# A change to a kernel

A Trainium2 kernel in Tile. Each change is traced through the code before it is run; then its result is given, and at the end why.

## The inputs

From the reference program:

~~~python
D_MODEL = 2048
BATCH = 1
SEQ = 256
DEPTH = 1
DEC_BATCH = 8
DEC_SEQ = 4
PAST_LEN = 2048
PAGE_SIZE = 128
MIX_WIDTH = D_MODEL
GLA_WIDTH = MIX_WIDTH // 2
HGRN_WIDTH = MIX_WIDTH - GLA_WIDTH
GLA_HEADS = 4
GLA_DK = GLA_WIDTH // 2 // GLA_HEADS
GLA_DV = GLA_WIDTH // GLA_HEADS
GLA_RANK = 16
GLA_TAU = 16.0
HGRN_EXPAND = 128
HGRN_HEADS = HGRN_WIDTH // HGRN_EXPAND
HGRN_DI = HGRN_WIDTH // HGRN_HEADS
D_FF = ((8 * D_MODEL // 3 + 255) // 256) * 256
CHUNK = 64
EPS = 1e-6
IN_SIZES = (GLA_HEADS * GLA_DK,
            GLA_HEADS * GLA_DK,
            GLA_WIDTH,
            GLA_RANK,
            GLA_WIDTH,
            HGRN_HEADS * HGRN_EXPAND,
            HGRN_HEADS * HGRN_EXPAND,
            HGRN_WIDTH,
            HGRN_WIDTH)
IN_WIDTH = sum(IN_SIZES)
kernel_name = "hymba_gla_hgrn2_macaron_step"
_drawn_inputs = setup_inputs
def setup_inputs(seed: int = 0) -> dict:
    key = jax.random.key(seed)
    ks = jax.random.split(key, 16)
    f32 = jnp.float32
    def nrm(k, shape, scale):
        return jax.random.normal(k, shape, f32) * scale
    return {
        "x_prompt": nrm(ks[0], (BATCH, SEQ, D_MODEL), 1.0),
        "x_sample": nrm(ks[1], (DEC_BATCH, DEC_SEQ, D_MODEL), 1.0),
        "state_gla": nrm(ks[2], (DEPTH, DEC_BATCH, GLA_HEADS, GLA_DK, GLA_DV), 1.0),
        "state_hgrn": nrm(ks[3], (DEPTH, DEC_BATCH, HGRN_HEADS, HGRN_EXPAND, HGRN_DI), 1.0),
        "norm_gains": 1.0 + nrm(ks[4], (DEPTH, 6, D_MODEL), 0.02),
        "ffn1_w_in": nrm(ks[5], (DEPTH, D_MODEL, 2 * D_FF), D_MODEL ** -0.5),
        "ffn1_w_out": nrm(ks[6], (DEPTH, D_FF, D_MODEL), D_FF ** -0.5),
        "ffn2_w_in": nrm(ks[7], (DEPTH, D_MODEL, 2 * D_FF), D_MODEL ** -0.5),
        "ffn2_w_out": nrm(ks[8], (DEPTH, D_FF, D_MODEL), D_FF ** -0.5),
        "mix_w_in": nrm(ks[9], (DEPTH, D_MODEL, IN_WIDTH), D_MODEL ** -0.5),
        "gla_w_gate_up": nrm(ks[10], (DEPTH, GLA_RANK, GLA_HEADS * GLA_DK), GLA_RANK ** -0.5),
        "gla_b_gate": nrm(ks[11], (DEPTH, GLA_HEADS * GLA_DK), 0.01),
        "gla_norm": 1.0 + nrm(ks[12], (DEPTH, GLA_DV), 0.02),
        "hgrn_gamma": nrm(ks[13], (DEPTH, HGRN_HEADS * HGRN_EXPAND), 0.1),
        "hgrn_norm": 1.0 + nrm(ks[14], (DEPTH, HGRN_DI), 0.02),
        "mix_w_out": nrm(ks[15], (DEPTH, MIX_WIDTH, D_MODEL), MIX_WIDTH ** -0.5),
    }
def setup_inputs(seed=0):
    import zlib
    import numpy as np
    out = dict(_drawn_inputs(seed))
    spreads = {}
    factors = {'gla_b_gate': 8.0, 'gla_norm': 5.893, 'hgrn_norm': 5.808}
    for name, (base, spread) in spreads.items():
        noise = np.random.default_rng([zlib.crc32(name.encode()), seed]).standard_normal(out[name].shape)
        drawn = base * np.exp(spread * noise) if base else spread * noise
        out[name] = __import__('jax').numpy.asarray(drawn.astype(out[name].dtype))
    for name, factor in factors.items():
        out[name] = (out[name] * factor).astype(out[name].dtype)
    return out
~~~

## The kernel

This version passes the check below. Parts that the changes do not touch are left out, as marked.

~~~python
import math
from contextlib import ExitStack
import concourse.bass as bass
import concourse.tile as tile
from concourse import mybir
from concourse.masks import make_identity
from concourse._compat import with_exitstack
F32 = mybir.dt.float32
F32R = mybir.dt.float32r
U8 = mybir.dt.uint8
AF = mybir.ActivationFunctionType
ALU = mybir.AluOpType
PSUM = bass.MemoryType.PSUM
P = 128
TP = 256
TS = 32
T = TP + TS
NB = 8
ST = 4
D = 2048
KT = D // P
DFF = 5632
CH = 512
NCH = DFF // CH
EPS = 1e-6
LEVELS = 8
QSCALE = 128.0 ** -0.5
RAW_BUFS = 3
HL_BUFS = 4
SCAN_LAG = 4
X_EARLY = 12
class Weights:
    def __init__(self, tc, rawp, hlp):
        self.tc, self.nc, self.rawp, self.hlp = tc, tc.nc, rawp, hlp
        self.srcs, self.raws, self.parts = [], {}, {}
        self.loaded = self.split = self.used = 0
        self.extra, self.extra_units = None, ()
        self.behind = None
    def begin_extra(self, pool, units):
        self.extra, self.extra_units = pool, units
    def add(self, src):
        self.srcs.append(src)
    def load(self):
        i, src = self.loaded, self.srcs[self.loaded]
        raw = self.rawp.tile([P, 1024], F32, name=f"raw{i}", tag="raw")
        if isinstance(src, list):
            for c, part in src:
                w = part.shape[2]
                self.nc.sync.dma_start(raw.rearrange("p (a b) -> p a b", b=512)[:, :, c:c + w], part)
        else:
            self.nc.sync.dma_start(raw.rearrange("p (a b) -> p a b", b=src.shape[2]), src)
        self.raws[i] = raw
        self.loaded += 1
    def fill(self):
        while self.loaded < min(len(self.srcs), self.split + RAW_BUFS):
            self.load()
    def part(self):
        for _ in self.pieces(1):
            pass
    def pieces(self, n):
        i = self.split
        raw = self.raws.pop(i)
        pool = self.extra if i in self.extra_units else self.hlp
        h = pool.tile([P, 1024], F32R, name=f"wh{i}", tag="wh")
        l = pool.tile([P, 1024], F32R, name=f"wl{i}", tag="wl")
        self.parts[i] = (h, l)
        self.split += 1
        for c in range(0, 1024, 1024 // n):
            c = slice(c, c + 1024 // n)
            i1 = self.nc.scalar.activation(h[:, c], raw[:, c], AF.Copy).ins
            i2 = self.nc.vector.tensor_tensor(l[:, c], raw[:, c], h[:, c].bitcast(F32), op=ALU.subtract).ins
            yield i1, i2
    def room(self):
        more = self.split in self.extra_units
        held = sum((i in self.extra_units) == more for i in range(self.used, self.split))
        return held < (2 if more else HL_BUFS)
    def ahead(self, most=99):
        if self.behind is not None:
            ins, self.behind = self.behind, None
            with self.tc.issue_after(ins):
                self.ahead(most)
            return
        self.fill()
        while self.split < len(self.srcs) and self.room() and most:
            self.part()
            self.fill()
            most -= 1
    def next(self):
        if self.used >= self.split:
            self.ahead()
        p = self.parts.pop(self.used)
        self.used += 1
        return p
@with_exitstack
def trunk_kernel(ctx, tc, x_prompt, x_sample, state_gla, state_hgrn, norm_gains, f1_in, f1_out, f2_in, f2_out,
# ... lines 96 to 98 left out
    V, S, G, PE = nc.vector, nc.scalar, nc.gpsimd, nc.tensor
    const = ctx.enter_context(tc.tile_pool(name="const", bufs=1))
    xpool = ctx.enter_context(tc.tile_pool(name="xpool", bufs=1))
    rawp = ctx.enter_context(tc.tile_pool(name="rawp", bufs=RAW_BUFS))
    hlp = ctx.enter_context(tc.tile_pool(name="hlp", bufs=HL_BUFS))
    mmp = ctx.enter_context(tc.tile_pool(name="mmp", bufs=5, space=PSUM))
    aux = ctx.enter_context(tc.tile_pool(name="aux", bufs=3, space=PSUM))
    sqp = ctx.enter_context(tc.tile_pool(name="sqp", bufs=2))
    colp = ctx.enter_context(tc.tile_pool(name="colp", bufs=2))
    tables = {AF.Exp: "natural_log_exp_and_others", AF.Ln: "natural_log_exp_and_others",
              AF.Sqrt: "sqrt_and_others", AF.Silu: "silu_and_others"}
    cur = {"set": None, "load": None, "users": []}
    def order(ins, before):
        tc.add_manual_dep(ins, before.name, mybir.DependencyInfo(mybir.DependencyClass.NoSync,
                                                                 mybir.DependencyReason.DATA), reason="act table")
    def act_set(func):
        if cur["set"] != tables[func]:
            ins = S.preload_act_table_set(tables[func]).ins
            for u in cur["users"]:
                order(ins, u)
            cur.update(set=tables[func], load=ins, users=[])
    def act(out, in_, func, **kw):
        act_set(func)
        ins = S.activation(out, in_, func, **kw).ins
        order(ins, cur["load"])
        cur["users"].append(ins)
        return ins
    def mmtile(name):
        return mmp.tile([P, 512], F32, name=name, tag="mm")
    def auxtile(name):
        return aux.tile([P, 512], F32, name=name, tag="aux")
    W = Weights(tc, rawp, hlp)
    def block_units(w, col, k0, nk, width=512):
        per = 1024 // width
        for k in range(k0, k0 + nk, per):
            W.add(w[k * P:(k + per) * P, col:col + width].rearrange("(k p) c -> p k c", p=P))
    def pair_units(w, col0, col1, nk):
        for k in range(0, nk, 2):
            W.add([(256 * i, w[k * P:(k + 2) * P, c:c + 256].rearrange("(k p) c -> p k c", p=P))
                   for i, c in enumerate((col0, col1))])
    def ffn_ops():
        ops = [("in", 0, 1)]
        for c in range(1, NCH - 1):
            ops += [("in", c, 1), ("out", c - 1, 1)]
        return ops + [("in", NCH - 1, 1), ("out", NCH - 2, 2)]
    def ffn_units(w_in, w_out):
        for kind, c, n in ffn_ops():
            if kind == "in":
                block_units(w_in, c * CH, 0, KT)
                block_units(w_in, DFF + c * CH, 0, KT)
            else:
                for o in range(4):
                    block_units(w_out, o * 512, 4 * c, 4 * n)
    HORDER = [("hfq", 0), ("hi", 0), ("hfq", 1), ("hi", 1), ("hfq", 2), ("hfq", 3)]
    def wider(n):
        return {i for i in range(n - 44, n + 4) if i // 2 % 3 == (n + 2) // 2 % 3}
    ffn_units(f1_in[0], f1_out[0])
    mixer_start = len(W.srcs)
    mi = mix_in[0]
    for g in range(2):
# ... lines 159 to 167 left out
    for o in range(4):
        block_units(mix_out[0], o * 512, 0, KT)
    ffn2_start = len(W.srcs)
    ffn_units(f2_in[0], f2_out[0])
    ident = const.tile([P, P], F32, name="ident")
    make_identity(nc, ident)
    onesD = const.tile([P, P], F32, name="onesD")
    G.memset(onesD, 1.0 / D)
    epst = const.tile([P, 1], F32, name="epst")
    G.memset(epst, EPS)
    gate = const.tile([P, 3], F32, name="gate")
    prm = const.tile([P, 111], F32, name="prm")
    hg1 = const.tile([P, 2 * KT], F32, name="hg1")
    lb = const.tile([P, 8], F32, name="lb")
    omlb = const.tile([P, 8], F32, name="omlb")
    AHEAD = 4
    UPDATED = 8
    EARLY = 4
    x = [xpool.tile([P, T], F32, name=f"x{k}") for k in range(KT)]
    y = [xpool.tile([P, T], F32, name=f"y{k}") for k in range(KT)]
    xh = [xpool.tile([P, T], F32R, name=f"xh{k}") for k in range(KT)]
    xl = [xpool.tile([P, T], F32R, name=f"xl{k}") for k in range(KT)]
    rt = xpool.tile([P, T], F32, name="rt")
    rp = xpool.tile([P, T], F32, name="rp")
    acc = xpool.tile([P, T], F32, name="acc")
    def gain(i, k):
        return prm[:, i * KT + k:i * KT + k + 1]
    def split_to(parts, src, col):
        i1 = S.activation(parts[0], src, AF.Copy, scale=col).ins
        i2 = V.scalar_tensor_tensor(parts[1], src, col, parts[0].bitcast(F32), op0=ALU.mult, op1=ALU.subtract).ins
        return i1, i2
    def split_x(gi, k):
        return split_to((xh[k], xl[k]), x[k], gain(gi, k))
    first = ExitStack()
    ldp = first.enter_context(tc.tile_pool(name="ld", bufs=4, side="right"))
    stage = ldp.tile([96, P], F32, name="stage", bufs=1)
    stage2 = ldp.tile([P, P], F32, name="stage2", bufs=1)
    G.memset(stage2, 0.0)
    S.dma_start(stage, norm_gains.rearrange("o g (k p) -> (o g k) p", p=P))
    G.dma_start(stage2[0:4, :], gla_b.rearrange("o (k p) -> (o k) p", p=P))
    G.dma_start(stage2[4:12, :], hgrn_gamma.rearrange("o (k p) -> (o k) p", p=P))
    G.dma_start(stage2[12:14, :], gla_norm.rearrange("o (k p) -> (o k) p", p=P))
    G.dma_start(stage2[14:15, :], hgrn_norm)
    xins = []
    for s in range(4):
        xin = ldp.tile([P, 3, 512], F32, name=f"xin{s}", tag="xin")
        V.memset(xin[:, 2, :], 0.0)
        nc.sync.dma_start(xin[:, 0:2, :], x_prompt[0, :, s * 512:(s + 1) * 512].rearrange("(t p) c -> p t c", p=P))
        nc.sync.dma_start(xin[0:TS, 2, :], x_sample[:, :, s * 512:(s + 1) * 512].rearrange("b t c -> (b t) c"))
        xins.append(xin)
        if s < RAW_BUFS:
            W.load()
    tp = auxtile("tp_prm")
    PE.transpose(tp[:, 0:96], stage, ident[0:96, 0:96])
    V.tensor_copy(prm[:, 0:96], tp[:, 0:96])
    def x_tile(k):
        s, c = k // 4, slice(k % 4 * P, (k % 4 + 1) * P)
        tp = auxtile(f"tp_x{k}")
        for t in range(2):
            PE.transpose(tp[:, t * P:(t + 1) * P], xins[s][:, t, c], ident)
        PE.transpose(tp[:, TP:TP + P], xins[s][:, 2, c], ident)
        if k % 2:
            S.activation(x[k], tp[:, 0:T], AF.Copy)
        else:
            V.tensor_copy(x[k], tp[:, 0:T])
        return split_x(0, k)
    pin = ()
    for k in range(AHEAD):
        if k % 2 == 0:
            unit = W.pieces(2)
        for part in (lambda: x_tile(k), lambda: next(unit)):
            with ExitStack() as es:
                for i in pin:
                    es.enter_context(tc.issue_after(i))
                pin = part()
        if k % 2 == 1:
            W.fill()
    def prm2():
        tp = auxtile("tp_prm2")
        PE.transpose(tp[:, 0:P], stage2, ident)
        V.tensor_copy(prm[:, 96:111], tp[:, 0:15])
    V.tensor_scalar(hg1[:, 0:KT], prm[:, 16:32], 0.5, None, op0=ALU.mult)
    V.tensor_scalar(hg1[:, KT:], prm[:, 80:96], 0.5, None, op0=ALU.mult)
    def lower_bounds():
        gam = prm[:, 100:108]
        V.tensor_tensor(lb, gam, gam, op=ALU.max)
        V.tensor_tensor(lb, gam, lb, op=ALU.subtract)
        act(lb, lb, AF.Exp)
        V.reciprocal(omlb, lb)
        V.tensor_tensor(omlb, lb, omlb, op=ALU.mult)
        V.tensor_tensor(lb, omlb, omlb, op=ALU.subtract)
        V.tensor_scalar(omlb, lb, -1.0, 1.0, op0=ALU.mult, op1=ALU.add)
    def sq_add(src, k, pool=0, late=KT, n=KT):
        sq = acc if k == 0 else sqp.tile([P, T], F32, name="sq", tag="sq")
        if k < late:
            ins = S.activation(sq, src, AF.Square).ins
        else:
            ins = V.tensor_tensor(sq, src, src, op=ALU.mult).ins
        if 0 < k < n:
            (G if k < pool else V).tensor_tensor(acc, acc, sq, op=ALU.add)
        return sq, ins
    def mean_cols(ms, parts, c0, c1, start):
        for i, part in enumerate(parts):
            for t, toks in enumerate(part):
                ins = PE.matmul(ms[:, c0 + t:c0 + t + 1], toks, onesD[:, 0:1], start=start and i + t == 0,
                                stop=i == len(parts) - 1, skip_group_check=True).ins
        rc = colp.tile([P, c1 - c0], F32, name="rc", tag="rc")
        act(rc, ms[:, c0:c1], AF.Sqrt, bias=epst)
        V.reciprocal(rc, rc)
        return rc, ins
    def spread(rc, name):
        ps = auxtile(name)
        for t in range(3):
            eye = ident if t < 2 else ident[:, P - TS:P]
            PE.matmul(ps[:, t * P:min(t * P + P, T)], rc[:, t:t + 1].broadcast_to([P, P]), eye, start=t == 0,
                      stop=True, skip_group_check=True)
        return ps
    def rstd(dst, parts, name):
        ms = auxtile(name)
        for i, part in enumerate(parts):
            PE.matmul(ms[:, 0:T], onesD, part, start=i == 0, stop=i == len(parts) - 1)
        act(dst, ms[:, 0:T], AF.Sqrt, bias=epst)
        return V.reciprocal(dst, dst).ins
    class PreNorm:
        def __init__(self, name, update, ahead):
            self.name, self.update, self.ahead, self.late = name, update, ahead, []
        def tick0(self, k):
            if k + self.ahead < KT:
                self.split = self.update(k + self.ahead)
        def tick1(self, k):
            if k < 8:
                with tc.issue_after(self.split[0]), tc.issue_after(self.split[1]):
                    for j in (2 * k, 2 * k + 1):
                        sq_add(x[j], j)
            if k == 9:
                ins = rstd(rt, (acc,), self.name)
                behind = [G.memset(gate[:, 0:1], 0.0).ins, V.tensor_copy(gate[:, 1:2], epst).ins,
                          S.activation(gate[:, 2:3], epst, AF.Copy).ins]
                with ExitStack() as es:
                    for i in behind:
                        order(i, ins)
                        es.enter_context(tc.issue_after(i))
                    for f in self.late:
                        f()
    class Fill:
        def __init__(self, pool, name, gains, gnext):
            self.gnext, self.name = gnext, name
            self.gains = pool.tile([P, EARLY], F32, name=f"{name}g")
            V.tensor_tensor(self.gains, gains[:, 0:EARLY], prm[:, gnext * KT:gnext * KT + EARLY], op=ALU.mult)
            self.tiles = [[[pool.tile([P, T], F32R, name=f"{name}{n}{p}{k}") for p in "hl"] for k in range(EARLY)]
                          for n in "xy"]
        def old(self):
            for k in range(EARLY):
                split_to(self.tiles[0][k], x[k], gain(self.gnext, k))
        def new(self, k):
            if k < EARLY:
                split_to(self.tiles[1][k], y[k], self.gains[:, k:k + 1])
        def products(self, mm, ps):
            self.ps = auxtile(self.name)
            n = 0
            for dst, parts in ((ps, self.tiles[0]), (self.ps[:, 0:T], self.tiles[1])):
                for k in range(EARLY):
                    for ready in mm(dst, k, parts[k], dst is not ps and k == EARLY - 1):
                        with ExitStack() as es:
                            if n >= 2:
                                es.enter_context(tc.issue_after(self.mean))
                            ready()
                        n += 1
                        if n == 8:
                            self.go()
        def scaled(self):
            self.sum = sqp.tile([P, T], F32, name="fsum", tag="pn")
            S.activation(self.sum, self.ps[:, 0:T], AF.Copy)
            V.tensor_tensor(self.sum, self.sum, self.scale[:, 0:T], op=ALU.mult)
        def total(self, ps):
            V.tensor_tensor(self.sum, self.sum, ps, op=ALU.add)
            return self.sum
    def post_norm(gcol, gnext, lasts, name, fill):
        parts = [[sq[:, c:c + P] for c in (0, P, T - P)] for sq in (acc, *(sq for sq, _ in lasts))]
        rc, fill.mean = mean_cols(auxtile(name), parts, 0, 3, True)
        with tc.issue_after(lasts[-1][1]):
            W.ahead(1)
        def update(k):
            V.tensor_tensor(y[k], y[k], fill.scale[:, 0:T], op=ALU.mult)
            ins = V.scalar_tensor_tensor(x[k], y[k], gcol(k), x[k], op0=ALU.mult, op1=ALU.add).ins
            return *split_x(gnext, k), ins
        def go():
            fill.scale = spread(rc, name + "s")
            for k in range(UPDATED):
                with ExitStack() as es:
                    if k == 1:
                        es.enter_context(tc.issue_after(ins[2]))
                    ins = update(k)
                if k == AHEAD:
                    W.behind = ins[0]
        fill.go = go
        return update
    def block(name, nk, rhs, evac, width=512, tick=None, tail=1, hold=False, most=99, fill=None):
        nf, per = width // P, 1024 // width
        nu = nk // per
        ps = [mmtile(f"{name}_{f}") for f in range(nf)]
        ws = [W.next() for _ in range(EARLY // per)] if fill else []
        def mm3(dst, w, f, k, parts, start, stop):
            c = (k % per) * width + f * P
            yield lambda: PE.matmul(dst, w[0][:, c:c + P], parts[0], start=start, stop=False)
            yield lambda: PE.matmul(dst, w[0][:, c:c + P], parts[1], start=False, stop=False)
            yield lambda: PE.matmul(dst, w[1][:, c:c + P], parts[0], start=False, stop=stop)
        def mm(w, f, k):
            if not fill or f or k >= EARLY:
                for ready in mm3(ps[f][:, 0:T], w, f, k, rhs(k), k == 0, k == nk - 1):
                    ready()
        if fill:
            fill.products(lambda dst, k, parts, stop: mm3(dst, ws[k // per], 0, k, parts, k == 0, stop), ps[0][:, 0:T])
        for u in range(nu - tail):
            w = ws.pop(0) if ws else W.next()
            for k in range(u * per, (u + 1) * per):
                for f in range(nf):
                    mm(w, f, k)
                if tick is not None:
                    tick(k)
            W.ahead(most)
            if fill and u == 5:
                fill.scaled()
        ws = [W.next() for _ in range(tail)]
        for f in range(nf):
            for k in range((nu - tail) * per, nk):
                mm(ws[k // per - (nu - tail)], f, k)
            evac(f, fill.total(ps[f][:, 0:T]) if fill and f == 0 else ps[f][:, 0:T])
        for k in range((nu - tail) * per, nk):
            if tick is not None:
                tick(k)
        if not hold:
            W.ahead()
    def xrhs(k):
        return xh[k], xl[k]
    def ffn(tag, gcol, gnext, pn, before, fill=None):
        final = gnext is None
        border = []
        with ExitStack() as pools:
            fp = pools.enter_context(tc.tile_pool(name=f"ffn{tag}", bufs=2))
            hid, final_tiles = {}, []
            def do_in(c):
                hh = fp.tile([P, 4, T], F32R, name=f"hh{tag}_{c}", tag="hh")
                hl = fp.tile([P, 4, T], F32R, name=f"hl{tag}_{c}", tag="hl")
                hid[c] = (hh, hl)
                gs = []
                def gate(g):
                    def run():
                        V.tensor_tensor(g, g, rt, op=ALU.mult)
                        act(g, g, AF.Silu)
                    return run
                def ev_gate(f, ps):
                    g = fp.tile([P, T], F32, name="g", tag="g", bufs=6)
                    gs.append(g)
                    if c == 0:
                        V.tensor_copy(g, ps)
                        pn.late.append(gate(g))
                    else:
                        V.tensor_tensor(g, ps, rt, op=ALU.mult)
                        act(g, g, AF.Silu)
                def ev_up(f, ps):
                    u = fp.tile([P, T], F32, name="u", tag="u", bufs=3)
                    V.tensor_tensor(u, ps, rt, op=ALU.mult)
                    V.tensor_tensor(u, u, gs[f], op=ALU.mult)
                    S.activation(hh[:, f, :], u, AF.Copy)
                    V.tensor_tensor(hl[:, f, :], u, hh[:, f, :].bitcast(F32), op=ALU.subtract)
                if c == 0:
                    block(f"gate{tag}_0", KT, xrhs, ev_gate, tick=pn.tick0, most=1 if final else 99, fill=fill)
                    before.close()
                    if not final:
                        border.append(Border(mixer_start, hg1, gnext))
                else:
                    block(f"gate{tag}_{c}", KT, xrhs, ev_gate)
                if final and c == 0:
                    last_pool()
                block(f"up{tag}_{c}", KT, xrhs, ev_up, tick=pn.tick1 if c == 0 else None)
            lasts, zs = [], []
            def last_pool():
                zp = pools.enter_context(tc.tile_pool(name="last", bufs=1, side="right", reuse_waits="tile"))
                for n in ("z", "x"):
                    final_tiles.append((zp.tile([P, 2, D], F32, name=f"{n}T"), zp.tile([P, D // 4], F32, name=f"{n}S"),
                                        zp.tile([P, 4, P], F32, name=f"{n}g")))
            def by_token(src, k, dst, _, group):
                tp = auxtile("tp_f")
                for t in range(2):
                    PE.transpose(tp[:, t * P:(t + 1) * P], src[:, t * P:(t + 1) * P], ident)
                S.activation(dst[:, :, k * P:(k + 1) * P], tp[:, 0:TP].rearrange("p (t c) -> p t c", c=P), AF.Copy)
            def samples(j, _, dst, group):
                tp = auxtile("tp_s")
                PE.transpose(tp[:, 0:P], group[:, j, :], ident)
                S.activation(dst[:, j * P:(j + 1) * P], tp[:, 0:P], AF.Copy)
            def do_out(c, n):
                hs = [hid.pop(c + i) for i in range(n)]
                if final:
                    zt, xt = final_tiles
                end = c + n == NCH
                if end:
                    act_set(AF.Sqrt)
                    if not final:
                        border[0].fill.old()
                for o in range(4):
                    def ev(f, ps):
                        k = 4 * o + f
                        if c == 0:
                            S.activation(y[k], ps, AF.Copy)
                        else:
                            V.tensor_tensor(y[k], ps, y[k], op=ALU.add)
                        if end:
                            m = KT - 1 if final else KT - 2
                            sq = sq_add(y[k], k, 0, m - 1, m)
                            if k >= m:
                                lasts.append(sq)
                            if not final:
                                border[0].fill.new(k)
                            else:
                                if k > 1:
                                    by_token(zs.pop(0), k - 2, *zt)
                                z = fp.tile([P, TP], F32, name="z", tag="u", bufs=3)
                                S.activation(z, y[k][:, 0:TP], AF.Copy, scale=gcol(k))
                                S.activation(zt[2][:, f, o * TS:(o + 1) * TS], y[k][:, TP:T], AF.Copy, scale=gcol(k))
                                zs.append(z)
                                if o == 3 and f:
                                    samples(f - 1, *zt)
                    block(f"out{tag}_{c}_{o}", 4 * n, lambda k: [t[:, k % 4, :] for t in hs[k // 4]], ev,
                          tail=2 if end and o == 3 else 1, hold=end and o == 3)
                    k = 4 * (c - 4) + o
                    if final and 0 <= k < KT:
                        G.tensor_copy(xt[2][:, k % 4, k // 4 * TS:(k // 4 + 1) * TS], x[k][:, TP:T])
                        if k >= KT - 4:
# ... lines 497 to 499 left out
            for kind, c, n in ffn_ops():
                do_out(c, n) if kind == "out" else do_in(c)
            if final:
                zt, xt = final_tiles
                def rest(s):
                    if s < 0:
                        by_token(zs.pop(0), KT - 2, *zt)
                        by_token(zs.pop(0), KT - 1, *zt)
                        samples(3, *zt)
                    elif 4 * s >= X_EARLY:
                        for k in range(4 * s, 4 * s + 4):
                            by_token(x[k], k, *xt)
# ... lines 512 to 514 left out
    def finish(last, rest, zt, xt):
        (zT, zS, _), (xT, xS, _) = zt, xt
        ms = auxtile("postf")
        rc, _ = mean_cols(ms, [[sq[:, t * P:(t + 1) * P] for t in range(2)] for sq in (acc, last)], 0, 2, True)
        four = []
        for sq in (acc, last):
            r = sqp.tile([P, 4, TS], F32, name="sq4", tag="pn")
# ... lines 522 to 524 left out
        rcs, _ = mean_cols(ms, four, 2, 3, False)
        def add(z, x, t):
            V.scalar_tensor_tensor(z, z, rc[:, t:t + 1] if t < 2 else rcs, x, op0=ALU.mult, op1=ALU.add)
# ... lines 528 to 538 left out
    def mixer(pn, border):
        with ExitStack() as mx:
            gp = mx.enter_context(tc.tile_pool(name="gp", bufs=2))
            cst = mx.enter_context(tc.tile_pool(name="cst", bufs=1))
            tmp = mx.enter_context(tc.tile_pool(name="tmp", bufs=2))
            sp = []
            def scan_pool():
                border.pools.close()
                sp.append(mx.enter_context(tc.tile_pool(name="scan", bufs=2, side="right", reuse_waits="tile")))
                for i in range(2):
                    its2.append(sp[0].tile([P, 256], F32, name=f"it{i}", bufs=1))
                    vs32.append(sp[0].tile([P, 512], F32, name=f"vs{i}", bufs=1))
                    qm.append(sp[0].tile([P, 9 * 64], F32R, name=f"qm{i}", bufs=1))
            ones = {dv: cst.tile([P, P], F32R, name=f"ones{dv}") for dv in (256, 128)}
            mk = cst.tile([P, 576], U8, name="mk")
            bmask = cst.tile([96, NB], F32, name="bmask")
            sel = cst.tile([P, TS], F32, name="sel")
            its2, vs32, qm = [], [], []
            aw, alr = y[KT - 2:], y[KT - 3]
            ahl = gp.tile([P, 32 * KT + 96], F32R, name="ahl", tag="V")
            Dg = cst.tile([P, 2, 2, P], F32, name="Dg")
            Ds = cst.tile([P, 2, TS], F32, name="Ds")
            Dflat = Dg.rearrange("p i a c -> p (i a) c")
            def setup():
                mi32 = sp[0].tile([P, 576], mybir.dt.int32, name="mi32", tag="E", bufs=3)
                bm32 = tmp.tile([96, NB], mybir.dt.int32, name="bm32", tag="qs")
                araw = tmp.tile([P, KT, 16], F32, name="araw", tag="ls")
# ... lines 566 to 588 left out
            pn.late.append(setup)
            def halves(t, h, right):
                v = t[:, :, 0:T if h <= 2 else TP].rearrange("p a (n two k) -> p a n two k", two=2, k=h)
                return v[:, :, :, 1 if right else 0, :]
            def group_tiles(nm):
                return {n: gp.tile([P, 2, T], F32, name=f"{n}_{nm}", tag=n) for n in ("q", "k", "pre")}
            def by_token(tp, src, src3):
                for t in range(2):
                    PE.transpose(tp[:, t * P:(t + 1) * P], src[:, t * P:(t + 1) * P], ident)
                PE.transpose(tp[0:96, TP:TP + P], src3, ident)
            def stack(dst, tp, low):
                S.activation(dst, tp[0:96, TP:TP + P], AF.Copy)
                r = slice(low, low + TS)
                V.tensor_tensor(dst[r, :], tp[r, TP:TP + P], dst[r, :].bitcast(F32), op=ALU.subtract)
            def vtiles(nm):
                vs32.append(vs32.pop(0))
                return (gp.tile([P, 2, 512], F32, name=f"V{nm}", tag="V"), vs32[-1],
                        gp.tile([96, 512], F32R, name=f"Vs{nm}", tag="Vs"))
            def ev_v(Vt, V32, Vs):
                def ev(f, ps):
                    vt = tmp.tile([P, TP + 96], F32, name="vt", tag="vt")
                    V.tensor_tensor(vt[:, 0:TP], ps[:, 0:TP], rt[:, 0:TP], op=ALU.mult)
                    V.tensor_tensor(vt[:, TP:].rearrange("p (n t) -> p n t", n=3),
                                    ps[:, TP:T].unsqueeze(1).broadcast_to([P, 3, TS]),
                                    rt[:, TP:T].unsqueeze(1).broadcast_to([P, 3, TS]), op=ALU.mult)
                    tp = auxtile("tp_v")
                    by_token(tp, vt, vt[:, TP:])
                    c = slice(f * P, (f + 1) * P)
                    S.activation(Vt[:, 0:2, c], tp[:, 0:TP].rearrange("p (t c) -> p t c", c=P), AF.Copy)
                    S.activation(V32[0:TS, c], tp[0:TS, TP:TP + P], AF.Copy)
                    stack(Vs[:, c], tp, TS)
                return ev
            def log_sigmoid(out, z):
                e = tmp.tile([P, T], F32, name="ls", tag="ls")
                S.activation(e, z, AF.Abs)
                act(e, e, AF.Exp, scale=-1.0)
                act(e, e, AF.Ln, bias=1.0)
                V.scalar_tensor_tensor(out, z, 0.0, e, op0=ALU.min, op1=ALU.subtract)
            def scan(d, Vt, V32, Vs, gla, ytile0, s0, sp_out, ss_out):
# ... lines 628 to 632 left out
                suf = sp[0].tile([P, 2, T], F32, name="suf", tag="suf", bufs=1)
                X = rp[:, 0:2 * P].rearrange("p (a c) -> p a c", c=P)
                loads = [(a, b0) for a in range(2) for b0 in range(0, NB, nb)]
                states = {}
                def load_state():
                    if loads:
                        a, b0 = loads.pop(0)
                        t = sp[0].tile([P, nb, dv], F32, name="s0", tag="s0", bufs=4)
                        nc.sync.dma_start(t, s0[b0:b0 + nb, a].rearrange("b p v -> p b v"))
                        states[a, b0] = t
                def own():
                    ps = auxtile("sc_d")
                    for i in range(2):
                        for a in range(2):
                            c = (i * 2 + a) * P
                            PE.matmul(ps[:, c:c + P], k[:, a, i * P:(i + 1) * P], q[:, a, i * P:(i + 1) * P],
                                      start=c == 0, stop=True, skip_group_check=True)
                    return ps
                def own_put(ps):
                    V.copy_predicated(Dflat, mk[:, 448:576].unsqueeze(1).broadcast_to([P, 4, P]),
                                      ps.rearrange("p (a c) -> p a c", c=P))
                def decay(lv):
                    h = 1 << lv
                    E = sp[0].tile([P, 2, T], F32, name=f"E{lv}", tag="E", bufs=3)
                    act(halves(E, h, True), halves(pre, h, True), AF.Exp, scale=ge)
                    if lv > 0:
                        act(halves(E, h, False), halves(suf, h, False), AF.Exp, scale=ge)
                    V.tensor_tensor(halves(E, h, True), halves(E, h, True), halves(q, h, True), op=ALU.mult)
                    if lv > 0:
                        V.tensor_tensor(halves(E, h, False), halves(E, h, False), halves(k, h, False), op=ALU.mult)
                    return E
                def sums(lv):
                    h = 1 << lv
                    def tot(right):
                        v = halves(pre, h, right)
                        return v[:, :, :, h - 1:h].broadcast_to(v.shape)
                    if lv == 0:
                        G.tensor_copy(halves(suf, h, False), halves(pre, h, True))
                        G.memset(halves(suf, h, True), 0.0)
                    else:
                        G.tensor_tensor(halves(suf, h, False), halves(suf, h, False), tot(True), op=ALU.add)
                    G.tensor_tensor(halves(pre, h, True), halves(pre, h, True), tot(False), op=ALU.add)
                def score(lv, E):
                    h = 1 << lv
                    L = E if lv > 0 else k
# ... lines 678 to 740 left out
                E = sp[0].tile([P, 2, T], F32, name="Ee", tag="E", bufs=3)
# ... lines 742 to 747 left out
                qs = tmp.tile([P, 2, TS], F32, name="qs", tag="qs")
# ... lines 749 to 759 left out
                def key_t(a):
                    tp = auxtile("tp_k")
                    by_token(tp, E[:, a, :], E3[:, a].rearrange("p n t -> p (n t)"))
                    return tp
                def key_e(a, tp):
                    kd = sp[0].tile([P, 2, P], F32, name="kd", tag="kd")
                    ks = sp[0].tile([96, P], F32R, name="ks", tag="ks")
                    V.tensor_copy(kd, tp[:, 0:TP].rearrange("p (t c) -> p t c", c=P))
                    stack(ks, tp, 2 * TS)
                    kds[a] = kd, ks
                def apart(a, b0):
                    src = kds[a][1] if gla else Vs[:, a * P:(a + 1) * P]
                    bd = sp[0].tile([96, nb, P], F32R, name="bd", tag="bd")
                    V.tensor_tensor(bd, src.bitcast(F32).unsqueeze(1).broadcast_to([96, nb, P]),
                                    bmask[:, b0:b0 + nb].unsqueeze(2).broadcast_to([96, nb, P]), op=ALU.mult)
                    bds[a, b0] = bd
# ... lines 776 to 788 left out
                def final(a):
                    kd, vc = kds[a][0], Vt[:, :, a * dv:(a + 1) * dv]
                    ps = auxtile("st")
                    for t in range(2):
                        PE.matmul(ps[:, 0:dv], kd[:, t, :], vc[:, t, :], start=t == 0, stop=t == 1)
                    st = tmp.tile([P, dv], F32, name="st", tag="st")
                    S.activation(st, ps[:, 0:dv], AF.Copy)
                    G.dma_start(sp_out[a], st)
                def halve(a, b0):
                    load_state()
                    s = states[a, b0]
                    for i in range(2):
                        hl = sp[0].tile([P, 512], F32R, name="hl", tag="hl")
                        v = hl.rearrange("p (b two c) -> p b two c", two=2, c=dv)
                        sv = s[:, i * nb // 2:(i + 1) * nb // 2, :]
                        S.activation(v[:, :, 0, :], sv, AF.Copy)
                        V.tensor_tensor(v[:, :, 1, :], sv, v[:, :, 0, :].bitcast(F32), op=ALU.subtract)
                        hls.setdefault((a, b0), []).append(hl)
# ... lines 807 to 827 left out
                def inter_a(a):
                    ss = pos[a][1]
                    its[a] = it = its2[a]
                    S.activation(it[0:2 * TS, 0:dv], ss[0:2 * TS, 0:dv], AF.Copy)
                    if not gla:
                        V.tensor_tensor(it[0:2 * TS, 0:dv], it[0:2 * TS, 0:dv], ss[0:2 * TS, dv:2 * dv], op=ALU.add)
                def inter_b(a):
                    for j in range(nv):
                        c0 = TP + j * TS
                        PE.matmul(pos[a][1][:, c0:c0 + TS], its[a][:, j * P:(j + 1) * P], sel, start=False, stop=True,
                                  skip_group_check=True)
                def norm_a(a):
                    for j in range(nv):
# ... lines 841 to 843 left out
                        sq = sqp.tile([P, T], F32, name="hsq", tag="sq")
# ... lines 845 to 848 left out
                    h = sqp.tile([P, T], F32R, name="nh", tag="pn")
                    l = sqp.tile([P, T], F32R, name="nl", tag="pn")
# ... lines 851 to 853 left out
                def norm_b(a):
                    mss[a] = auxtile("hms")
                    for j in range(2):
                        PE.matmul(mss[a][:, 0:T], ones[dv], sqs[a][j], start=j == 0, stop=j == 1)
                def norm_c(a):
                    r0 = tmp.tile([P, T], F32, name="r0", tag="lsg")
                    r1 = tmp.tile([P, T], F32, name="r1", tag="ls")
                    m = tmp.tile([P, T], F32, name="hm", tag="mx")
# ... lines 862 to 903 left out
            gens, later = [], []
            def tick(k=None):
                due = list(later)
                step(k)
                for f in due:
                    f.pop(0)()
                    if not f:
                        later.remove(f)
            def step(k):
                if k is not None and gens and gens[0][2] and k < SCAN_LAG:
                    return
                while gens:
                    try:
                        next(gens[0][1])
                        return
                    except StopIteration:
                        gens.pop(0)
            def written(i):
                while gens and gens[0][0] <= i or later and i == 9:
                    tick()
            def ev_gla(d, first):
                def ev(f, ps):
                    dst = d["q"][:, f, :] if f < 2 else d["k"][:, f - 2, :]
                    scale = QSCALE if f < 2 else 1.0
                    if first:
                        V.tensor_copy(dst, ps)
                        pn.late.append(lambda: V.scalar_tensor_tensor(dst, dst, scale, rt, op0=ALU.mult, op1=ALU.mult))
                    else:
                        V.scalar_tensor_tensor(dst, ps, scale, rt, op0=ALU.mult, op1=ALU.mult)
                return ev
            def a_lr():
                ps = mmtile("a_lr")
                for k in range(KT):
                    for i, m in enumerate(xrhs(k)):
                        PE.matmul(ps[:, 0:T], ahl[:, 32 * k:32 * k + P], m, start=k + i == 0, stop=k + i == KT)
                V.tensor_tensor(alr[0:32, :], ps[0:32, 0:T], rt[0:32, :], op=ALU.mult)
            def gla_decay(d, g):
                for f in range(2):
                    a = 2 * g + f
                    zp = auxtile("zp")
                    PE.matmul(zp[:, 0:T], aw[g][:, f * P:(f + 1) * P], alr, start=True, stop=True)
                    z = tmp.tile([P, T], F32, name="z", tag="z")
                    V.tensor_scalar(z, zp[:, 0:T], prm[:, 96 + a:97 + a], None, op0=ALU.add)
                    log_sigmoid(d["pre"][:, f, :], z)
            def ev_hgrn(d, g):
                def ev(f, ps):
                    z = tmp.tile([P, T], F32, name="z", tag="z")
                    ls = tmp.tile([P, T], F32, name="lsg", tag="lsg")
# ... lines 952 to 958 left out
                    m = tmp.tile([P, T], F32, name="mx", tag="mx")
# ... lines 960 to 968 left out
            for g in range(2):
# ... lines 970 to 975 left out
                if g == 0:
                    block("v0", KT, xrhs, ev_v(*vt), tick=pn.tick1)
                    lower_bounds()
                    a_lr()
                    gla_decay(d, g)
                else:
                    gla_decay(d, g)
                    block("v1", KT, xrhs, ev_v(*vt), tick=tick)
                gens.append((g, scan(d, *vt, True, 4 * g, state_gla[0][:, 2 * g:2 * g + 2],
                                     sgp[0, 0, 2 * g:2 * g + 2], sgs[0][:, 2 * g:2 * g + 2]), True))
            ds, vts = {}, {}
            for kind, g in HORDER:
                if kind == "hi":
                    written(g)
                    vts[g] = vtiles(f"h{g}")
                    block(f"hi{g}", KT, xrhs, ev_v(*vts[g]), tick=tick)
                else:
                    written(g)
                    ds[g] = group_tiles(f"h{g}")
                    block(f"hfq{g}", KT, xrhs, ev_hgrn(ds[g], g), tick=tick)
                for j in list(ds):
                    if j // 2 in vts:
                        c = slice((j % 2) * 256, (j % 2 + 1) * 256)
                        vt, v32, vs = vts[j // 2]
                        gens.append((2 + j, scan(ds.pop(j), vt[:, :, c], v32[:, c], vs[:, c], False, 8 + 2 * j,
                                                 state_hgrn[0][:, 2 * j:2 * j + 2], shp[0, 0, 2 * j:2 * j + 2],
                                                 shs[0][:, 2 * j:2 * j + 2]), kind == "hfq"))
            def ev_gate(n):
                def ev(f, ps):
                    t = 4 * n + f
                    z = tmp.tile([P, T], F32, name="z", tag="z")
                    V.tensor_tensor(z, ps, rt, op=ALU.mult)
                    if n < 2:
                        s = tmp.tile([P, T], F32, name="lsg", tag="lsg")
# ... lines 1010 to 1017 left out
            def split_y(t):
                S.activation(xh[t], y[t], AF.Copy)
                V.tensor_tensor(xl[t], y[t], xh[t].bitcast(F32), op=ALU.subtract)
            def tick_silu(k):
                if k == 13:
                    written(9)
                    act_set(AF.Silu)
                else:
                    tick(k)
            def tick_last(k):
                if k < 12:
                    split_y(k)
            for n in range(4):
                block(f"gate{n}", KT, xrhs, ev_gate(n), tick=(tick, tick, tick_silu, tick_last)[n])
            for t in range(12, KT):
                split_y(t)
            act_set(AF.Sqrt)
        lasts = []
        border = Border(ffn2_start, prm[:, 3 * KT:], 4)
        border.fill.old()
        for o in range(4):
            def ev(f, ps):
                k = 4 * o + f
                S.activation(y[k], ps, AF.Copy)
                sq = sq_add(y[k], k, 0, KT - 2, KT - 2)
                border.fill.new(k)
                if k >= KT - 2:
                    lasts.append(sq)
            block(f"mo{o}", KT, xrhs, ev, tail=2 if o == 3 else 1, hold=o == 3)
        return post_norm(lambda k: gain(3, k), 4, lasts, "postm", border.fill), border
    class Border:
        def __init__(self, n, gains, gnext):
            self.pools = ExitStack()
            W.begin_extra(self.pools.enter_context(tc.tile_pool(name=f"hx{gnext}", bufs=2, side="right")), wider(n))
            self.fill = Fill(self.pools.enter_context(tc.tile_pool(name=f"fl{gnext}", bufs=1, side="right")),
                             f"fill{gnext}", gains, gnext)
    pn = PreNorm("pre1", x_tile, AHEAD)
    pn.late.append(prm2)
    u, border = ffn(1, lambda k: hg1[:, k:k + 1], 2, pn, first)
    u, border = mixer(PreNorm("pre2", u, UPDATED), border)
    ffn(2, lambda k: hg1[:, KT + k:KT + k + 1], None, PreNorm("pre3", u, UPDATED), border.pools, border.fill)
_INS = ["x_prompt", "x_sample", "state_gla", "state_hgrn", "norm_gains", "ffn1_w_in", "ffn1_w_out", "ffn2_w_in",
        "ffn2_w_out", "mix_w_in", "gla_w_gate_up", "gla_b_gate", "gla_norm", "hgrn_gamma", "hgrn_norm", "mix_w_out"]
_OUTS = [(1, 256, 2048), (8, 4, 2048), (1, 1, 4, 128, 256), (1, 1, 8, 128, 128), (1, 8, 4, 128, 256),
         (1, 8, 8, 128, 128)]
def _masks():
    import numpy as np
    m = np.zeros((128, 584), np.int32)
    s = np.arange(128)[:, None]
    for lv in range(7):
        t = np.array([t for t in range(128) if (t >> lv) & 1])[None, :]
        m[:, lv * 64:(lv + 1) * 64] = (s >> lv) == (t >> lv) - 1
    m[:, 448:576] = np.eye(128)
    m[0:96, 576:] = (s[0:96] % 32 >> 2) == np.arange(8)[None, :]
    return m
def kernel(**inputs):
    import numpy as _np
    import concourse.bacc as _bacc
    import concourse.tile as _tile
    from concourse import mybir as _mybir
    from concourse.bass_utils import run_bass_kernel_spmd as _run
    nc = _bacc.Bacc("TRN2", target_bir_lowering=False, num_devices=1)
    arrays, args = {}, []
    for name in _INS + ["masks"]:
        a = _masks() if name == "masks" else _np.ascontiguousarray(inputs[name])
        arrays[f"in_{name}_dram"] = a
        args.append(nc.dram_tensor(f"in_{name}_dram", a.shape, _mybir.dt.from_np(a.dtype), kind="ExternalInput").ap())
    for i, shape in enumerate(_OUTS):
        args.append(nc.dram_tensor(f"out_{i}_dram", shape, _mybir.dt.float32, kind="ExternalOutput").ap())
    with _tile.TileContext(nc) as tc:
        trunk_kernel(tc, *args)
    r = _run(nc, [arrays], core_ids=[0])
    return tuple(r.results[0][f"out_{i}_dram"] for i in range(len(_OUTS)))
~~~

## The check

Each version is built for the chip and then run in the instruction-level simulator with its race detector on. The run must end, and the outputs must be finite and agree with the reference within bounds. A version can fail by a data race, a semaphore race, a deadlock, NaN or inf, wrong values, a read of memory that it has not written, or a refusal by the build. The simulator fills memory that was never written with NaN and refuses most reads of bytes that still belong to an earlier tile. Tile gives a tile its slot at its first write; tiles of one tag take their slots in the order in which the code first writes them, while other ready work may be reordered; a deadlock over slots is found when the kernel is built. The race detector takes semaphore waits and drains, with what follows from them, as order. Queue order serves between TensorE's matmuls and transposes, except in the row-tile case below; on another engine it does not order a compute instruction's write after an earlier compute instruction's read, whatever the distance. It also counts as data races, when nothing orders them, two engines on one PSUM bank and 32-partition quadrant, reads included; two matmuls from different row tiles of one tiling mode into one bank and quadrant; and two Pool instructions in which different Q7 cores both read or both write the same 16 partitions, the cores being counted from each operand's start partition. A wait on an engine's compute instruction covers its earlier compute instructions. Most reads of SBUF or PSUM bytes last written under another tensor's name are refused, padding included.

## Change 1, to the kernel above

~~~diff
--- before.py
+++ after.py
@@ -28,6 +28,7 @@
 RAW_BUFS = 3
 HL_BUFS = 4
 SCAN_LAG = 4
+WARM = 7
 X_EARLY = 12
 class Weights:
     def __init__(self, tc, rawp, hlp):
@@ -51,6 +52,13 @@
             self.nc.sync.dma_start(raw.rearrange("p (a b) -> p a b", b=src.shape[2]), src)
         self.raws[i] = raw
         self.loaded += 1
+    def load_row(self, k):
+        if k == 0:
+            self.raws[self.loaded] = self.rawp.tile([P, 1024], F32, name=f"raw{self.loaded}", tag="raw")
+        w = self.srcs[self.loaded].shape[2]
+        self.nc.sync.dma_start(self.raws[self.loaded][:, k * w:(k + 1) * w], self.srcs[self.loaded][:, k, :])
+        if (k + 1) * w == 1024:
+            self.loaded += 1
     def fill(self):
         while self.loaded < min(len(self.srcs), self.split + RAW_BUFS):
             self.load()
@@ -180,6 +188,7 @@
     hg1 = const.tile([P, 2 * KT], F32, name="hg1")
     lb = const.tile([P, 8], F32, name="lb")
     omlb = const.tile([P, 8], F32, name="omlb")
+    FIRST = 2
     AHEAD = 4
     UPDATED = 8
     EARLY = 4
@@ -199,7 +208,7 @@
     def split_x(gi, k):
         return split_to((xh[k], xl[k]), x[k], gain(gi, k))
     first = ExitStack()
-    ldp = first.enter_context(tc.tile_pool(name="ld", bufs=4, side="right"))
+    ldp = first.enter_context(tc.tile_pool(name="ld", bufs=8, side="right"))
     stage = ldp.tile([96, P], F32, name="stage", bufs=1)
     stage2 = ldp.tile([P, P], F32, name="stage2", bufs=1)
     G.memset(stage2, 0.0)
@@ -208,46 +217,66 @@
     G.dma_start(stage2[4:12, :], hgrn_gamma.rearrange("o (k p) -> (o k) p", p=P))
     G.dma_start(stage2[12:14, :], gla_norm.rearrange("o (k p) -> (o k) p", p=P))
     G.dma_start(stage2[14:15, :], hgrn_norm)
+    warm = auxtile("warm")
+    for _ in range(WARM):
+        PE.matmul(warm[:, 0:P], onesD, onesD, start=True, stop=True)
     xins = []
-    for s in range(4):
-        xin = ldp.tile([P, 3, 512], F32, name=f"xin{s}", tag="xin")
-        V.memset(xin[:, 2, :], 0.0)
-        nc.sync.dma_start(xin[:, 0:2, :], x_prompt[0, :, s * 512:(s + 1) * 512].rearrange("(t p) c -> p t c", p=P))
-        nc.sync.dma_start(xin[0:TS, 2, :], x_sample[:, :, s * 512:(s + 1) * 512].rearrange("b t c -> (b t) c"))
+    def load_x(j):
+        xin = ldp.tile([P, 3, TP], F32, name=f"xin{j}", tag="xin")
+        (V if j == 0 else G).memset(xin[:, 2, :], 0.0)
+        c = slice(j * TP, (j + 1) * TP)
+        nc.sync.dma_start(xin[:, 0:2, :], x_prompt[0, :, c].rearrange("(t p) c -> p t c", p=P))
+        nc.sync.dma_start(xin[0:TS, 2, :], x_sample[:, :, c].rearrange("b t c -> (b t) c"))
         xins.append(xin)
-        if s < RAW_BUFS:
-            W.load()
+    load_x(0)
+    W.load_row(0)
+    W.load_row(1)
+    load_x(1)
+    W.load()
+    load_x(2)
+    W.load()
+    load_x(3)
+    load_x(4)
     tp = auxtile("tp_prm")
     PE.transpose(tp[:, 0:96], stage, ident[0:96, 0:96])
     V.tensor_copy(prm[:, 0:96], tp[:, 0:96])
     def x_tile(k):
-        s, c = k // 4, slice(k % 4 * P, (k % 4 + 1) * P)
+        xin, c = xins[k // 2], slice(k % 2 * P, (k % 2 + 1) * P)
         tp = auxtile(f"tp_x{k}")
         for t in range(2):
-            PE.transpose(tp[:, t * P:(t + 1) * P], xins[s][:, t, c], ident)
-        PE.transpose(tp[:, TP:TP + P], xins[s][:, 2, c], ident)
-        if k % 2:
-            S.activation(x[k], tp[:, 0:T], AF.Copy)
-        else:
-            V.tensor_copy(x[k], tp[:, 0:T])
-        return split_x(0, k)
-    pin = ()
-    for k in range(AHEAD):
-        if k % 2 == 0:
-            unit = W.pieces(2)
-        for part in (lambda: x_tile(k), lambda: next(unit)):
-            with ExitStack() as es:
-                for i in pin:
-                    es.enter_context(tc.issue_after(i))
-                pin = part()
+            PE.transpose(tp[:, t * P:(t + 1) * P], xin[:, t, c], ident)
+        PE.transpose(tp[:, TP:TP + P], xin[:, 2, c], ident)
+        ins = split_to((xh[k], xl[k]), tp[:, 0:T], gain(0, k))
+        with tc.issue_after(ins[0]), tc.issue_after(ins[1]):
+            if k % 2:
+                S.activation(x[k], tp[:, 0:T], AF.Copy)
+            else:
+                V.tensor_copy(x[k], tp[:, 0:T])
+        return ins
+    unit = []
+    def x_first(k):
+        ins = x_tile(k)
+        if k < 4:
+            if k % 2 == 0:
+                unit.append(W.pieces(2))
+            with tc.issue_after(ins[0]), tc.issue_after(ins[1]):
+                ins = next(unit[-1])
         if k % 2 == 1:
+            if k >= 5:
+                with tc.issue_after(ins[0]), tc.issue_after(ins[1]):
+                    W.ahead(1)
             W.fill()
+            if k // 2 + 4 < KT // 2:
+                load_x(k // 2 + 4)
+        return ins
+    for k in range(FIRST):
+        x_first(k)
     def prm2():
         tp = auxtile("tp_prm2")
         PE.transpose(tp[:, 0:P], stage2, ident)
         V.tensor_copy(prm[:, 96:111], tp[:, 0:15])
-    V.tensor_scalar(hg1[:, 0:KT], prm[:, 16:32], 0.5, None, op0=ALU.mult)
-    V.tensor_scalar(hg1[:, KT:], prm[:, 80:96], 0.5, None, op0=ALU.mult)
+        V.tensor_scalar(hg1[:, 0:KT], prm[:, 16:32], 0.5, None, op0=ALU.mult)
+        V.tensor_scalar(hg1[:, KT:], prm[:, 80:96], 0.5, None, op0=ALU.mult)
     def lower_bounds():
         gam = prm[:, 100:108]
         V.tensor_tensor(lb, gam, gam, op=ALU.max)
@@ -292,8 +321,8 @@
         def __init__(self, name, update, ahead):
             self.name, self.update, self.ahead, self.late = name, update, ahead, []
         def tick0(self, k):
-            if k + self.ahead < KT:
-                self.split = self.update(k + self.ahead)
+            for j in range(k + self.ahead, min(KT, k + self.ahead + 1)):
+                self.split = self.update(j)
         def tick1(self, k):
             if k < 8:
                 with tc.issue_after(self.split[0]), tc.issue_after(self.split[1]):
@@ -432,7 +461,7 @@
                     S.activation(hh[:, f, :], u, AF.Copy)
                     V.tensor_tensor(hl[:, f, :], u, hh[:, f, :].bitcast(F32), op=ALU.subtract)
                 if c == 0:
-                    block(f"gate{tag}_0", KT, xrhs, ev_gate, tick=pn.tick0, most=1 if final else 99, fill=fill)
+                    block(f"gate{tag}_0", KT, xrhs, ev_gate, tick=pn.tick0, most=1 if final else 0, fill=fill)
                     before.close()
                     if not final:
                         border.append(Border(mixer_start, hg1, gnext))
@@ -1051,7 +1080,7 @@
             W.begin_extra(self.pools.enter_context(tc.tile_pool(name=f"hx{gnext}", bufs=2, side="right")), wider(n))
             self.fill = Fill(self.pools.enter_context(tc.tile_pool(name=f"fl{gnext}", bufs=1, side="right")),
                              f"fill{gnext}", gains, gnext)
-    pn = PreNorm("pre1", x_tile, AHEAD)
+    pn = PreNorm("pre1", x_first, FIRST)
     pn.late.append(prm2)
     u, border = ffn(1, lambda k: hg1[:, k:k + 1], 2, pn, first)
     u, border = mixer(PreNorm("pre2", u, UPDATED), border)
~~~

### Trace

1. The hunks, in order.
- `WARM = 7`: a constant.
- `load_row(k)`: writes half of a `raw` tile (tag "raw", 3 slots) and advances `loaded` on the second half.
- `FIRST = 2`: number of x tiles made before the first block.
- `ldp`: bufs goes from 4 to 8, with `xin` now [P, 3, 256].
- `warm`: one aux PSUM tile with seven matmuls on `onesD`.
- `load_x(j)`: loads 256 columns and appends to `xins`; loads 0 to 4 come up front, the others come from `x_first`.
- `x_tile`: splits straight from PSUM, then copies to `x[k]` behind that.
- `x_first`: x tile, weight pieces, `W.ahead(1)`, fill, `load_x`.
- `prm2`: now also holds the two `hg1` writes.
- `tick0`: a `range` of one index. `gate1_0` gets `most=0`.
- `PreNorm("pre1", x_first, FIRST)`.

2. Does `load_row` fill raw 0 correctly? `block_units` with width 512 gives a source of [128, 2, 512], so w = 512. k=0 creates `raw0` and writes columns 0:512. k=1 writes 512:1024, and `(k + 1) * w == 1024` sets `loaded` to 1. Two `W.load()` calls then make it 3, which matches three raw slots. `pieces(2)` reads raw0 columns 0:512 for `x_first(0)` and 512:1024 for `x_first(1)`. Both halves are written under the name `raw0`.

3. Space of `xin` in `ld`: before, 4 x 3 x 512 x 4 = 24576 bytes per partition; after, 8 x 3 x 256 x 4 = 24576. There is no growth.

4. Warm matmuls: `onesD` is written by `G.memset(onesD, 1.0 / D)` earlier and Tile draws that dependency. The output is 128 fp32 columns in one bank, each with start=True. Nothing reads `warm`, and its slot is one of three aux slots, reusable once the matmuls are done. All seven are TensorE writes from the same full-array tile, so queue order serves.

5. Does `split_to` from PSUM stay legal? `S.activation(xh[k], tp[:, 0:T], Copy, scale=col)` reads PSUM and writes SBUF. The `V.scalar_tensor_tensor` has one PSUM tensor input (`tp`), one SBUF tensor input (`xh[k]`) and a pointer scalar in `prm`. The Trainium skill's PSUM page allows a VectorE instruction one PSUM tensor input, and there is one here. ScalarE and VectorE both read the same bank; the second split needs `xh[k]` from the first, and the `x[k]` copy stands in the same bank as both. For k odd, ScalarE's copy against VectorE's split is a same-bank pair of two engines within one tensor, which Tile serializes. The `issue_after` edges point from later-written to earlier-written instructions, so no cycle appears. `gain(0, k)` reads `prm[:, k]`, written by the `tp_prm` copy before.

6. Does each matmul of `gate1_0` have its x tile? `x_first(0)` and `x_first(1)` come first. tick0(0) gives `range(2, 3)`, so tile 2. tick0(1) makes tile 3, then unit 1 uses k = 2, 3. In the middle, tick0(6) makes tile 8, used by unit 4. tick0(13) makes tile 15. The tail uses 14 and 15, and tick0(14) gives the empty `range(16, 16)`. All are in time.

7. Do the weights keep up with `most=0`? Unit 0 is split by the first two x tiles, with `split` = 1. `x_first(2)` and `x_first(3)` split unit 1 in two pieces. `x_first(5)` calls `W.ahead(1)` for unit 2, 7 for unit 3, and so on up to 15 for unit 7. At u=1, used=1 and split=2; at u=2, used=2 and split=3; at the tail, used=7 and split=8. At most two pairs are held against four slots. The raw loads run by `fill` up to `split + 3`: after `x_first(1)`, `loaded` becomes 4 and raw3 takes raw0's slot, whose readers are both already traced. No hang is seen here.

8. Are the columns of `xins` the right ones? `load_x(0)` to `load_x(4)` are called up front, so `xins` holds columns groups 0, 1, 2, 3, 4. At k=1, `k // 2 + 4` = 4 < 8 calls `load_x(4)` again, appended at index 5. k=3 appends group 5 at index 6, k=5 appends group 6 at index 7, and k=7 appends group 7 at index 8. k=9 gives 8, which stops. So the list is 0, 1, 2, 3, 4, 4, 5, 6, 7. `x_tile(10)` takes `xins[5]`, which is group 4: x[10] gets columns 1024:1152 where 1280:1408 belongs. x[12] gets group 5 and x[14] group 6. Tiles 10 to 15 hold shifted data. This is certain, finite and large, so wrong values would reach the outputs if the run got there.

9. Nine `xin` tiles share eight slots. The ninth waits for the readers of the first, the transposes of x tiles 0 and 1, which precede it in the code. It closes without a cycle. Its memset on GpSimd covers plane 2 before the sample DMA into rows 0:32, ordered as an overlap by Tile.

10. Who writes `hg1` before its first read? The two `V.tensor_scalar(hg1...)` lines now run only inside `prm2`. `pn.late.append(prm2)` is drained in `tick1` at `k == 9`, which is the tick of the block `up1_0`. In `do_in(0)` the order is: `block("gate1_0", ..., tick=pn.tick0)`, `before.close()`, `border.append(Border(mixer_start, hg1, gnext))`, then `block("up1_0", ..., tick=pn.tick1)`. `Border.__init__` builds `Fill`, whose constructor issues at once `V.tensor_tensor(self.gains, gains[:, 0:EARLY], prm[:, gnext * KT:...], op=ALU.mult)` with `gains` = `hg1`. That reads `hg1[:, 0:4]`, 16 bytes per partition.

11. Could another writer or a reordering save it? The only writers of `hg1` are the two moved lines. Dependencies come from the order of tracing: the read is traced first, so the later write is placed after it, never before. `hg1` has had no write at all when `Fill` reads it, and its slot is due only at its first write. The finding is a read of never-written memory, on every schedule.

12. The other `hg1` reads, `gcol` in post-norm, come after `up1_0` and are fine. Other operand of that multiply, `prm[:, 32:36]`, was written by `tp_prm`. The `self.split` used by `tick1` is `x_first(15)`'s return, a pair of instructions, since `W.ahead(1)` does not replace `ins`.

13. Weighing: two faults are certain. The `xins` shift shows only when outputs are compared. The read of `hg1[:, 0:EARLY]` in `Fill` before `prm2` has run is met earlier, when the kernel is built or as the simulator reaches that VectorE multiply. The forecast is a failure by reading memory that was never written, with wrong values standing behind it.

Verdict before the run: it reads memory that it has not written, or goes out of bounds (chance of passing: 2 in 100).

### Result

The version read memory that it had not written, or went out of bounds.

~~~text
RuntimeError: Attempt to read data for sbuf tensor hg1_90 (id: 11) accessed memory that's uninitialized
~~~

## Trying a fix

Steps 10 and 11 found it: `hg1_90` in the message is the `hg1` that `Fill` reads before `prm2` runs. Both writes must be traced before `Border`, outside `prm2`; only `prm2`'s own copy can wait. Step 8's duplicate `load_x(4)` is mended as well.

~~~diff
--- before.py
+++ after.py
@@ -237,5 +237,4 @@
     W.load()
     load_x(3)
-    load_x(4)
     tp = auxtile("tp_prm")
     PE.transpose(tp[:, 0:96], stage, ident[0:96, 0:96])
@@ -276,6 +275,6 @@
         PE.transpose(tp[:, 0:P], stage2, ident)
         V.tensor_copy(prm[:, 96:111], tp[:, 0:15])
-        V.tensor_scalar(hg1[:, 0:KT], prm[:, 16:32], 0.5, None, op0=ALU.mult)
-        V.tensor_scalar(hg1[:, KT:], prm[:, 80:96], 0.5, None, op0=ALU.mult)
+    V.tensor_scalar(hg1[:, 0:KT], prm[:, 16:32], 0.5, None, op0=ALU.mult)
+    V.tensor_scalar(hg1[:, KT:], prm[:, 80:96], 0.5, None, op0=ALU.mult)
     def lower_bounds():
         gam = prm[:, 100:108]
~~~

Both `hg1` halves are now written from `prm` columns that `tp_prm` filled, before `Fill` reads them. `load_x` runs for 0 to 3 up front and 4 to 7 at k = 1, 3, 5, 7, so `xins[k // 2]` is the right group and eight tiles fill eight slots. Group 4 arrives before tile 8 needs it. The remaining risk is a fault in the PSUM splits or the weight order that the early stop hid; none shows in the code. Chance of passing: 88 in 100.

The patched version passed the check.

The pass confirms both mends together: `hg1` is written before `Fill` reads it, and `xins` gets eight groups in order. Neither hunk was run alone, and the patched version was not run on a chip. The patch cures the fault and adds no manual order. It gives up the deferral of the two writes and the fifth load up front. The try says that both writes must come before `Border`, and that is too strict: `Fill` reads only `hg1[:, 0:EARLY]`, and `hg1[:, KT:]` is first read in the second `ffn`, so by the printed lines that write could have stayed in `prm2`; that form was not run. Keeping `load_x(4)` there and using `k // 2 + 5` in both printed places would mend the list as well.

## Why change 1 failed

The deciding rule is the check's refusal of bytes that were never written; Tile draws a dependency from the order of tracing, so a write traced after a read cannot serve it. Before the change both lines stood at top level and were traced before `ffn` was called.

The second fault falls under the bound on values: `xins[k // 2]` is right only if group `k // 2` stands at that index of the list.

A chip would be harmed by the first fault too. The code scales the first four `y` tiles by gains computed from whatever bytes lay there, and those products enter column block `f == 0` of whichever block is given this `fill`; the mixer's call with it is not in the printed lines. The values that result were not run.

The trace in hindsight. The forecast of the change was right. Steps 10 and 11 decided it, by setting the point at which `pn.late` is drained against the `Border` call and by showing that no reordering saves the read. The result settles that this fault is met as a simulator error. Step 8's second fault recounts correctly: nine entries, of which `x_tile(10)` takes group 4. Its wrong values were not run. The patched version calls `load_x` for 0 to 3 up front and for 4 to 7 later, which gives eight entries. No verdict rested on left-out lines.

To carry over. When a write to a tile moves into a deferred callback, find when the callback list is drained and compare that with every reader, including those in constructors that issue instructions at once. When up-front loads grow in number, write out the index list of the loads that follow.
